# A change to a kernel

A Trainium2 kernel in raw Bass. Each change is traced through the code before it is run; then its result is given, and at the end why.

## The inputs

From the reference program:

~~~python
D_MODEL = 1024
BATCH = 1
SEQ = 256
DEPTH = 2
CHUNK = 64
Q_BLOCK = 128
N_A_LAYERS = DEPTH // 2
N_B_LAYERS = DEPTH - N_A_LAYERS
CONV_WIDTH = 31
N_HEADS = 8
QK_NOPE_DIM = 128
QK_ROPE_DIM = 64
QK_DIM = QK_NOPE_DIM + QK_ROPE_DIM
V_HEAD_DIM = 128
KV_LORA_RANK = D_MODEL // 4
Q_LORA_RANK = 3 * KV_LORA_RANK // 2
ROPE_THETA = 10000.0
SOFTMAX_SCALE = QK_DIM ** -0.5
N_GROUPS = 4
EXPERTS_PER_GROUP = 8
N_EXPERTS = N_GROUPS * EXPERTS_PER_GROUP
TOP_K_IN_GROUP = 2
D_EXPERT = D_MODEL // 2
EPS = 1e-6
MASK_VALUE = -1e30
kernel_name = "conv_mla_yoco_hier_moe_block"
_drawn_inputs = setup_inputs
def setup_inputs(seed: int = 0) -> dict:
    key = jax.random.key(seed)
    ks = iter(jax.random.split(key, 40))
    def nrm(shape, scale):
        return jax.random.normal(next(ks), shape, jnp.float32) * scale
    def gain(shape):
        return 1.0 + nrm(shape, 0.05)
    D, NA, NB, L = D_MODEL, N_A_LAYERS, N_B_LAYERS, DEPTH
    x = nrm((BATCH, SEQ, D), 1.0)
    offsets = jax.random.randint(next(ks), (BATCH, 1), 0, 64) * CHUNK
    positions = (jnp.arange(SEQ, dtype=jnp.int32)[None, :] + offsets).astype(jnp.int32)
    return {
        "x": x,
        "positions": positions,
        "a_norm_g": gain((NA, D)),
        "a_pw1_w": nrm((NA, D, 2 * D), D ** -0.5),
        "a_pw1_b": nrm((NA, 2 * D), 0.01),
        "a_dw_w": nrm((NA, CONV_WIDTH, D), CONV_WIDTH ** -0.5),
        "a_dw_b": nrm((NA, D), 0.01),
        "a_ln_g": gain((NA, D)),
        "a_ln_b": nrm((NA, D), 0.01),
        "a_pw2_w": nrm((NA, D, D), D ** -0.5),
        "a_pw2_b": nrm((NA, D), 0.01),
        "kv_norm_g": gain((D,)),
        "w_dkv": nrm((D, KV_LORA_RANK), D ** -0.5),
        "kv_latent_g": gain((KV_LORA_RANK,)),
        "w_kr": nrm((D, QK_ROPE_DIM), D ** -0.5),
        "w_ukv": nrm((KV_LORA_RANK, N_HEADS * (QK_NOPE_DIM + V_HEAD_DIM)), KV_LORA_RANK ** -0.5),
        "k_norm_g": gain((QK_DIM,)),
        "b_norm_g": gain((NB, D)),
        "w_dq": nrm((NB, D, Q_LORA_RANK), D ** -0.5),
        "q_latent_g": gain((NB, Q_LORA_RANK)),
        "w_uq": nrm((NB, Q_LORA_RANK, N_HEADS * QK_DIM), Q_LORA_RANK ** -0.5),
        "q_norm_g": gain((NB, QK_DIM)),
        "w_o": nrm((NB, N_HEADS * V_HEAD_DIM, D), (N_HEADS * V_HEAD_DIM) ** -0.5),
        "ffn_norm_g": gain((L, D)),
        "w_group": nrm((L, D, N_GROUPS), D ** -0.5),
        "b_group": nrm((L, N_GROUPS), 0.01),
        "w_router": nrm((L, D, N_EXPERTS), D ** -0.5),
        "b_router": nrm((L, N_EXPERTS), 0.01),
        "w_gate_up": nrm((L, N_EXPERTS, D, 2 * D_EXPERT), D ** -0.5),
        "w_down": nrm((L, N_EXPERTS, D_EXPERT, D), D_EXPERT ** -0.5),
    }
def setup_inputs(seed=0):
    import zlib
    import numpy as np
    out = dict(_drawn_inputs(seed))
    spreads = {}
    factors = {'a_pw1_b': 4.057,
     'a_ln_b': 4.956,
     'a_pw2_b': 2.751,
     'kv_latent_g': 2.836,
     'k_norm_g': 4.324,
     'b_norm_g': 3.982,
     'q_latent_g': 3.818,
     'q_norm_g': 3.104,
     'b_group': 3.074,
     'b_router': 3.521}
    for name, (base, spread) in spreads.items():
        noise = np.random.default_rng([zlib.crc32(name.encode()), seed]).standard_normal(out[name].shape)
        drawn = base * np.exp(spread * noise) if base else spread * noise
        out[name] = jnp.asarray(drawn.astype(out[name].dtype))
    for name, factor in factors.items():
        out[name] = (out[name] * factor).astype(out[name].dtype)
    return out
~~~

## The kernel

This version passes the check below. Parts that the changes do not touch are left out, as marked.

~~~python
from contextlib import ExitStack
import numpy as np
import concourse.bass as bass
from concourse import mybir
ALU = mybir.AluOpType
ACT = mybir.ActivationFunctionType
F32 = mybir.dt.float32
F32R = mybir.dt.float32r
I32 = mybir.dt.int32
AX_X = mybir.AxisListType.X
P = 128
EPS = 1e-6
NEG = 1e30
CAP = 64
# ... lines 15 to 17 left out
GROUPS = 4
SPLIT = 4
def trunk_kernel(nc: bass.Bass, a, out):
    _, S, D = a["x"].shape
    L, NE, _, FF2 = a["w_gate_up"].shape
    F = FF2 // 2
    TT = S // P
    KD = D // P
    KF = F // P
    CW = a["a_dw_w"].shape[1]
# ... lines 28 to 32 left out
    QK = a["k_norm_g"].shape[0]
# ... lines 34 to 37 left out
    NR = GROUPS + NE
    PASSES = -(-S // CAP)
    PAIRS = NE // 2
    HALF = 512
    assert TT == 2 and D == 2 * HALF and NOPE == P and DV == P and PAIR == P and KF * P == F and NE == 32
    with ExitStack() as ctx:
        def sb(name, shape, dt=F32):
            return ctx.enter_context(nc.sbuf_tensor(name, shape, dt))
        def sem(name):
            return ctx.enter_context(nc.semaphore(name))
        bank = [ctx.enter_context(nc.psum_tensor(f"bank{i}", [P, HALF], F32)) for i in range(8)]
        UNIT = 4 * D
# ... lines 50 to 56 stand in the diff
        o3 = o2 + (RQ // P) * H * QK
        w_dkvr_sb = ring[:, 0:o1].rearrange("p (k c) -> p k c", k=KD)
        w_dq_sb = ring[:, o1:o2].rearrange("p (k c) -> p k c", k=KD)
        w_uq_sb = ring[:, o2:o3].rearrange("p (k c) -> p k c", k=RQ // P)
        w_ukv_sb = ring[:, 3 * UNIT:4 * UNIT].rearrange("p (k c) -> p k c", k=RKV // P)
        w_o_sb = ring[:, 4 * UNIT:6 * UNIT].rearrange("p (k c) -> p k c", k=H)
        assert o3 <= 3 * UNIT
        h = sb("h", [P, TT, D])
        xn = sb("xn", [P, TT, D])
        xT = sb("xT", [P, KD, S])
        NC_ = PASSES * NE + 2
        ident = sb("ident", [P, P])
        upto = sb("upto", [P, P])
        ones = sb("ones", [P, P])
# ... lines 71 to 76 stand in the diff
        iota_i = sb("iota_i", [P, CAP], I32)
        iota = sb("iota", [P, CAP])
        iota_m = sb("iota_m", [P, CAP])
        wr = sb("wr", [P, L, KD, NR])
        br = sb("br", [P, L, NR])
        qk_gr = sb("qk_gr", [P, 2, ROPE])
        mask = sb("mask", [P, S])
# ... lines 84 to 92 left out
        rr = sb("rr", [P, 4])
        lg = sb("lg", [P, TT, NR])
        gmx = sb("gmx", [P, TT])
        gex = sb("gex", [P, TT, GROUPS])
# ... lines 97 to 102 left out
        oh1 = sb("oh1", [P, TT, NE])
        oh2 = sb("oh2", [P, TT, NE])
        mx1 = sb("mx1", [P, TT])
        mx2 = sb("mx2", [P, TT])
        eix = sb("eix", [P, TT])
        w1 = sb("w1", [P, TT])
        w2 = sb("w2", [P, TT])
        picked = sb("picked", [P, TT, NE])
        slot = sb("slot", [P, TT, NC_])
        gate = sb("gate", [P, TT, NC_])
        cmx = sb("cmx", [P, 4])
        npairs_i = sb("npairs_i", [P, 1], I32)
# ... lines 115 to 120 left out
        with ExitStack() as dense:
            def dense_sb(name, shape, dt=F32):
                return dense.enter_context(nc.sbuf_tensor(name, shape, dt))
            xT2 = dense_sb("xT2", [P, KD, S])
            arena = dense_sb("arena", [P, 16640])
        with ExitStack() as sparse:
            def moe_sb(name, shape, dt=F32):
                return sparse.enter_context(nc.sbuf_tensor(name, shape, dt))
            x_hi, x_lo = moe_sb("x_hi", [P, TT, D], F32R), moe_sb("x_lo", [P, TT, D], F32R)
            w_hi, w_lo = moe_sb("w_hi", [P, SPLIT, D], F32R), moe_sb("w_lo", [P, SPLIT, D], F32R)
            xs = moe_sb("xs", [P, 2, KD, PAIR], F32R)
            hs = moe_sb("hs", [P, 2, KF, PAIR], F32R)
            pick = moe_sb("pick", [P, TT, PAIR], F32R)
            hid = moe_sb("hid", [P, 2, KF, CAP])
# ... lines 135 to 141 stand in the diff
        def view(offset, *shape):
            n = int(np.prod(shape))
            v = arena[:, offset:offset + n]
            if len(shape) == 1:
                return v
# ... lines 147 to 155 stand in the diff
        pw2_b_row = view(7168, D)
        q_tok = view(0, TT, H * QK)
        q_h = q_tok.rearrange("p t (h c) -> p t h c", h=H)
        k_tok = view(3072, TT, H, NOPE)
        krh = view(5120, TT, H, ROPE)
        qrr = view(6144, TT, H, ROPE)
        v_tok = view(7168, TT, H, DV)
        kTn = view(9216, H, S)
# ... lines 164 to 183 left out
        row_loads = []
# ... lines 185 to 195 left out
        def col(name, k=0, n=1):
            return cols[:, spots[name] + k:spots[name] + k + n]
        def over(ap, n):
            return ap.unsqueeze(2).to_broadcast([P, ap.shape[1], n])
        def sc_junk(i, n):
            return arena[:, 9216 + i * HALF:9216 + i * HALF + n]
        def head_block(n):
# ... lines 203 to 205 left out
            return (dst[0:ROPE if rot else P, 4 * hg:4 * hg + 4, t * P:(t + 1) * P], rot,
                    col("k_gn") if kind == 0 else col("q_gn"))
        def prob_bank(n):
            return (6, 7, 0, 1, 2, 3)[n]
        def prob_block(n):
# ... lines 211 to 234 stand in the diff
        w_c, w_uq, w_ukv, w_o = sem("w_c"), sem("w_uq"), sem("w_ukv"), sem("w_o")
        ang_ready, trig = sem("ang_ready"), sem("trig")
        c_done, csq, crms_ready, cn_ready = sem("c_done"), sem("csq"), sem("crms_ready"), sem("cn_ready")
        ctr_done, cT_ready = sem("ctr_done"), sem("cT_ready")
        kvmm_done, kv_evac, qmm_done, q_evac = sem("kvmm_done"), sem("kv_evac"), sem("qmm_done"), sem("q_evac")
        kss_ready, krms_ready, k_ready = sem("kss_ready"), sem("krms_ready"), sem("k_ready")
        qss_ready, qrms_ready, q_ready = sem("qss_ready"), sem("qrms_ready"), sem("q_ready")
        hd_tr, hd_dve, hd_act = sem("hd_tr"), sem("hd_dve"), sem("hd_act")
        sc_done, smax_ready, exp_done, p_ready = sem("sc_done"), sem("smax_ready"), sem("exp_done"), sem("p_ready")
        ptr_done, pT_dve, pT_act = sem("ptr_done"), sem("pT_dve"), sem("pT_act")
        o_done, o_dve, o_act, wo_done = sem("o_done"), sem("o_dve"), sem("o_act"), sem("wo_done")
        out_done = sem("out_done")
        block = ctx.enter_context(nc.Block())
# ... lines 248 to 256 stand in the diff
                r0 = HALF if u % 3 == 1 else 0
                src = src[bass.ds(ex, 1), r0:r0 + HALF, :].rearrange("e (k p) c -> (e p) k c", p=P)
                sp.dma_start(unit_sb[u], src).then_inc(E[l][f"unit_in{u}"], 16)
            def experts(l, first):
                e = E[l]
# ... lines 262 to 268 stand in the diff
                    for u in range(6):
                        sp.wait_ge(e["lo_ready"], 24 * it - (24 - 4 * (u + 1)))
# ... lines 271 to 282 stand in the diff
            sp.dma_start(w_dkvr_sb[:, :, RKV:RKV + ROPE], a["w_kr"].rearrange("(k p) c -> p k c", p=P)).then_inc(w_c, 16)
            sp.dma_start(w_dq_sb, a["w_dq"][0].rearrange("(k p) c -> p k c", p=P)).then_inc(w_c, 16)
            sp.dma_start(w_uq_sb, a["w_uq"][0].rearrange("(k p) c -> p k c", p=P)).then_inc(w_uq, 16)
            sp.dma_start(w_ukv_sb, a["w_ukv"].rearrange("(k p) c -> p k c", p=P)).then_inc(w_ukv, 16)
            sp.dma_start(w_o_sb, a["w_o"][0].rearrange("(k p) c -> p k c", p=P)).then_inc(w_o, 16)
# ... lines 288 to 295 stand in the diff
            out_t = out[0].rearrange("(t p) d -> p t d", p=P)
            for j in range(4):
                tt, hf = j // 2, j % 2
                sp.wait_ge(h_ready[4], j + 1)
                sp.dma_start(out_t[:, tt, hf * HALF:(hf + 1) * HALF], h[:, tt, hf * HALF:(hf + 1) * HALF]).then_inc(out_done, 16)
            sp.wait_ge(out_done, 64)
        @block.gpsimd
        def _(pool):
            nc.gpsimd.memset(ident[:, :], 0.0).then_inc(zeroed, 1)
            nc.gpsimd.memset(upto[:, :], 1.0).then_inc(zeroed, 1)
            nc.gpsimd.memset(mask[:, :], 0.0).then_inc(zeroed, 1)
            nc.gpsimd.memset(both[:, :], 0.0).then_inc(zeroed, 1)
            pool.wait_ge(zeroed, 4)
            nc.gpsimd.affine_select(out=ident[:, :], in_=ident[:, :], compare_op=ALU.not_equal, fill=1.0, base=0,
                                    pattern=[[-1, P]], channel_multiplier=1).then_inc(const_ready, 1)
            nc.gpsimd.affine_select(out=upto[:, :], in_=upto[:, :], compare_op=ALU.is_ge, fill=0.0, base=0,
                                    pattern=[[1, P]], channel_multiplier=-1).then_inc(const_ready, 1)
            nc.gpsimd.memset(mask[0:CHUNK, S - CHUNK:S], -NEG).then_inc(const_ready, 1)
            nc.gpsimd.memset(ones[:, :], 1.0).then_inc(const_ready, 1)
            nc.gpsimd.memset(mean_w[:, :], 1.0 / D).then_inc(const_ready, 1)
            nc.gpsimd.memset(eps_c[:, :], EPS).then_inc(const_ready, 1)
            nc.gpsimd.memset(slot[:, :, :], -1.0).then_inc(const_ready, 1)
            nc.gpsimd.memset(gate[:, :, :], 0.0).then_inc(const_ready, 1)
            nc.gpsimd.iota(iota_i[:, :], pattern=[[1, CAP]], base=0, channel_multiplier=0).then_inc(const_ready, 1)
            for half in range(2):
                nc.gpsimd.affine_select(out=both[:, :], in_=both[:, :], compare_op=ALU.not_equal, fill=1.0, base=-half * CAP,
                                        pattern=[[-1, CAP]], channel_multiplier=1).then_inc(const_ready, 1)
                pool.wait_ge(const_ready, 10 + half)
            nc.gpsimd.memset(u_sb[:, :, 0:PAD], 0.0).then_inc(u_zero, 1)
            pool.wait_ge(small_in, 16)
# ... lines 326 to 341 stand in the diff
            act.dma_start(pw2_b_row, a["a_pw2_b"].to_broadcast([P, D])).then_inc(small_in, 16)
            for l in range(L):
                act.dma_start(wr[:, l, :, 0:GROUPS], a["w_group"][l].rearrange("(k p) g -> p k g", p=P)).then_inc(small2_in, 16)
                act.dma_start(wr[:, l, :, GROUPS:NR], a["w_router"][l].rearrange("(k p) g -> p k g", p=P)).then_inc(small2_in, 16)
                act.dma_start(br[:, l, 0:GROUPS], a["b_group"][l:l + 1].to_broadcast([P, GROUPS])).then_inc(small2_in, 16)
                act.dma_start(br[:, l, GROUPS:NR], a["b_router"][l:l + 1].to_broadcast([P, NE])).then_inc(small2_in, 16)
            act.dma_start(qk_gr[:, 0, :], a["k_norm_g"][NOPE:QK].unsqueeze(0).to_broadcast([P, ROPE])).then_inc(small2_in, 16)
            act.dma_start(qk_gr[:, 1, :], a["q_norm_g"][0:1, NOPE:QK].to_broadcast([P, ROPE])).then_inc(small2_in, 16)
            act.dma_start(inv_freq[:, :], a["inv_freq"].to_broadcast([P, HR])).then_inc(small2_in, 16)
            act.dma_start(pos_i[:, :], a["positions"][0].rearrange("(t p) -> p t", p=P), allow_slow_non_contiguous=True).then_inc(small2_in, 16)
            def norm(i):
                for t in range(TT):
                    if i == 0:
                        act.wait_ge(x_in, 16)
                        act.wait_ge(const_ready, 11)
                    else:
                        act.wait_ge(h_ready[i], 2 * t + 2)
                    nc.scalar.activation(xn[:, t, :], h[:, t, :], ACT.Square,
                                         accum_out=ss[:, t:t + 1]).then_inc(ssq, 1)
                act.wait_ge(ssq, 2 * i + 2)
# ... lines 362 to 373 stand in the diff
            act.wait_ge(var_done, 1)
            nc.scalar.activation(std_t, bank[1][:, 0:S], ACT.Sqrt, bias=eps_c[:, :]).then_inc(lstd_ready, 1)
            for m in range(KD):
                act.wait_ge(dn_ready, m + 1)
                nc.scalar.activation(cv[:, m, :], cv[:, m, :], ACT.Silu, scale=col("ln_g", m), bias=col("ln_b", m)).then_inc(c_ready, 1)
            def experts(l):
                e = E[l]
# ... lines 381 to 392 stand in the diff
                        if c % 4 == 0:
                            act.wait_ge(e[f"unit_in{c // 4}"], 16 * it + 16)
                        act.wait_ge(e["chunk_free"], 24 * it + c + 1)
                        nc.scalar.copy(w_hi[:, c % SPLIT, :], raw[:, c, :]).then_inc(e["hi_ready"], 1)
                def out_of(banks, dst, wait, n, done):
                    act.wait_ge(e[wait], n)
                    nc.scalar.copy(dst[:, 0:HALF], bank[banks][:, :])
                    nc.scalar.copy(dst[:, HALF:D], bank[banks + 1][:, :]).then_inc(e[done], 1)
                def silu(n):
                    act.wait_ge(e["sum_done"], n)
                    nc.scalar.activation(sil[:, :, :], bank[0][:, 0:KF * CAP].rearrange("p (k c) -> p k c", k=KF),
                                         ACT.Silu).then_inc(e["silu_done"], 1)
                def tokens_high(n):
                    act.wait_ge(e["xtr_done"], n)
                    for b in range(2):
                        ins = nc.scalar.copy(xs[:, :, 4 * b:4 * b + 4, 0:CAP].rearrange("p s k c -> p k s c"),
                                             bank[4 + b][:, :].rearrange("p (k s c) -> p k s c", k=4, s=2))
# ... lines 410 to 415 stand in the diff
                    high(it, 4, 11)
                    out_of(0, u_rows, "chunk_free", SPLIT + 24 * it + 8, "u_ready")
# ... lines 418 to 422 left out
                    out_of(0, u_rows, "chunk_free", SPLIT + 24 * it + 20, "u_ready")
# ... lines 424 to 427 left out
                    nc.scalar.copy(pwT[:, :, :].rearrange("p s t -> p (s t)"), bank[1][:, :]).then_inc(e["pwT_ready"], 1)
# ... lines 429 to 434 left out
            nc.scalar.activation(cos[:, :, :], ang[:, :, :], ACT.Sin, scale=0.5).then_inc(trig, 1)
            for b in range(4):
                act.wait_ge(xT_ready, 8 + b + 1)
                t, kh = b // 2, b % 2
                for j in range(4):
                    k = 4 * kh + j
                    ins = nc.scalar.activation(xT2[:, k, t * P:(t + 1) * P], bank[b][:, j * P:(j + 1) * P], ACT.Copy,
                                               scale=col("b_norm_g", k))
# ... lines 443 to 451 left out
            nc.scalar.activation(rms[:, 0:2], ss[:, 0:2], ACT.Sqrt, scale=1.0 / RKV, bias=eps_c[:, :]).then_inc(crms_ready, 1)
            nc.scalar.activation(rms[:, 2:4], ss[:, 2:4], ACT.Sqrt, scale=1.0 / RQ, bias=eps_c[:, :]).then_inc(crms_ready, 1)
            for i in range(2 * 4):
# ... lines 455 to 458 left out
                nc.scalar.copy(v_tok[:, t, 2 * ch:2 * ch + 2, :], src[:, :, 1, :]).then_inc(kv_evac, 1)
            for i, (ready, got) in enumerate(((kss_ready, krms_ready), (qss_ready, qrms_ready))):
                act.wait_ge(ready, 1)
                nc.scalar.activation(r_h[:, i, :], ss_h[:, i, :], ACT.Sqrt, scale=1.0 / QK, bias=eps_c[:, :]).then_inc(got, 1)
            for n in range(1, 16, 2):
                act.wait_ge(hd_tr, n + 1)
                dst, rot, g = head_block(n)
                if rot:
                    nc.scalar.copy(dst, bank[n % 8][0:ROPE, :].rearrange("p (h q) -> p h q", h=4)).then_inc(hd_act, 1)
                else:
                    nc.scalar.activation(dst, bank[n % 8][:, :].rearrange("p (h q) -> p h q", h=4), ACT.Copy,
                                         scale=g).then_inc(hd_act, 1)
# ... lines 471 to 476 left out
            for n in range(1, 6, 2):
                act.wait_ge(ptr_done, n + 1)
                nc.scalar.copy(prob_block(n), bank[prob_bank(n)][:, :].rearrange("p (a q) -> p a q", a=4)).then_inc(pT_act, 1)
# ... lines 480 to 486 left out
        def _(pe):
            pe.wait_ge(const_ready, 11)
            pe.wait_ge(rows_in, 16 * (len(row_loads) + 1))
# ... lines 490 to 494 left out
            def norm(i):
                for b in range(4):
                    t, kh = b // 2, b % 2
                    pe.wait_ge(xn_ready, 2 * i + t + 1)
                    for j in range(4):
                        k = 4 * kh + j
                        ins = nc.tensor.transpose(bank[b][:, j * P:(j + 1) * P], xn[:, t, k * P:(k + 1) * P], ident[:, :])
                    ins.then_inc(tr_done, 1)
            norm(0)
# ... lines 504 to 520 stand in the diff
            ins.then_inc(mean_done, 1)
            for m in range(KD):
                pe.wait_ge(sq_ready, m + 1)
                ins = nc.tensor.matmul(bank[1][:, 0:S], mean_w[:, :], xT[:, m, :], start=(m == 0), stop=(m == KD - 1))
            ins.then_inc(var_done, 1)
            pe.wait_ge(w_pw2, 16)
            pe.wait_ge(u_ready, KD)
# ... lines 528 to 535 left out
            def experts(l):
                e = E[l]
                norm(1 + 2 * l)
                if l == 0:
                    pe.wait_ge(small2_in, 16 * (4 * L + 4))
                pe.wait_ge(xT_ready, 4 * (2 + 2 * l))
                for t in range(TT):
# ... lines 543 to 555 stand in the diff
                        for i, (t, part) in enumerate(((0, x_hi), (0, x_lo), (1, x_hi), (1, x_lo))):
                            ins = nc.tensor.matmul(bank[4 + b][:, :], pick[:, t, :], part[:, t, b * HALF:(b + 1) * HALF],
                                                   start=(i == 0), stop=(i == 3))
# ... lines 559 to 574 left out
                def add_parts(n):
                    pe.wait_ge(e["u_ready"], n)
# ... lines 577 to 580 left out
                def scatter(j, it, added, base):
# ... lines 582 to 587 left out
                    for s in range(2):
                        ins = nc.tensor.matmul(bank[6 + j % 2][:, :], pwT[:, s, t * P:(t + 1) * P],
                                               y_rows[:, s, hf * HALF:(hf + 1) * HALF], start=(s == 0), stop=(s == 1))
                    ins.then_inc(e["s_done"], 1)
                def gates_across(n):
                    pe.wait_ge(e["pw_ready"], n)
                    for s in range(2):
# ... lines 595 to 604 stand in the diff
                    pe.wait_ge(e["pwT_ready"], it + 1)
                    rows_times(it, xs[:, 0, :, :], 0, 8, 0)
                    scatter(0, it, e["s_added"], 4 * it)
# ... lines 608 to 721 left out
        def _(dve):
            dve_n = [0]
            V = nc.vector
            def link(ins):
                dve_n[0] += 1
                ins.then_inc(dve_step, 1)
# ... lines 728 to 734 stand in the diff
            dve.wait_ge(cols_ready, 1)
            def norm(i, g):
# ... lines 737 to 746 stand in the diff
                for b in range(4):
                    t, kh = b // 2, b % 2
                    dve.wait_ge(tr_done, 4 * i + b + 1)
                    dst = xT[:, 4 * kh:4 * kh + 4, t * P:(t + 1) * P]
                    src = bank[b][:, :].rearrange("p (k q) -> p k q", k=4)
                    if g is None:
                        V.tensor_copy(dst, src).then_inc(xT_ready, 1)
                    else:
# ... lines 755 to 772 stand in the diff
                V.tensor_tensor(cv[:, m, :], cv[:, m, :], bank[0][:, 0:S], ALU.subtract).then_inc(diff_ready, 1)
            dve.wait_ge(lstd_ready, 1)
            link(V.reciprocal(rstd_t, std_t))
            for m in range(KD):
                V.tensor_tensor(cv[:, m, :], cv[:, m, :], rstd_t, ALU.mult).then_inc(dn_ready, 1)
            dve.wait_ge(hb_ready, 2)
            for j in range(4):
                t, hf = j // 2, j % 2
                dve.wait_ge(pw2_done, j + 1)
                V.tensor_tensor(h[:, t, hf * HALF:(hf + 1) * HALF], bank[4 + j][:, :], h[:, t, hf * HALF:(hf + 1) * HALF],
                                ALU.add).then_inc(h_ready[1], 1)
            def experts(l):
# ... lines 785 to 798 stand in the diff
                link(V.tensor_tensor(geq[:, :, :], iota_m[:, 0:G].unsqueeze(1).to_broadcast([P, TT, G]), over(gix[:, :], G), ALU.is_equal))
                link(V.tensor_scalar(geq[:, :, :], geq[:, :, :], NEG, -NEG, ALU.mult, ALU.add))
                link(V.tensor_tensor(em[:, :, :].rearrange("p t (g x) -> p t g x", g=G),
                                     lg[:, :, G:NR].rearrange("p t (g x) -> p t g x", g=G),
                                     geq[:, :, :].unsqueeze(3).to_broadcast([P, TT, G, EG]), ALU.add))
                im = iota_m[:, 0:NE].unsqueeze(1).to_broadcast([P, TT, NE])
                for mx, oh in ((mx1, oh1), (mx2, oh2)):
                    link(V.tensor_reduce(mx[:, :], em[:, :, :], AX_X, ALU.max))
                    link(V.tensor_tensor(eeq[:, :, :], em[:, :, :], over(mx[:, :], NE), ALU.is_equal))
                    link(V.tensor_tensor(eeq[:, :, :], eeq[:, :, :], im, ALU.mult))
                    link(V.tensor_reduce(eix[:, :], eeq[:, :, :], AX_X, ALU.min))
                    link(V.tensor_tensor(oh[:, :, :], im, over(eix[:, :], NE), ALU.is_equal))
# ... lines 811 to 822 stand in the diff
                link(V.tensor_tensor(w2[:, :], w1[:, :], w2[:, :], ALU.mult))
                link(V.tensor_tensor(oh1[:, :, :], oh1[:, :, :], over(w1[:, :], NE), ALU.mult))
                link(V.tensor_tensor(oh2[:, :, :], oh2[:, :, :], over(w2[:, :], NE), ALU.mult))
# ... lines 826 to 832 stand in the diff
                link(ins)
                link(V.tensor_reduce(cmx[:, 0:1], bank[5][:, 2 * NE:3 * NE], AX_X, ALU.max))
# ... lines 835 to 841 stand in the diff
                        V.tensor_tensor(w_lo[:, c % SPLIT, :], raw[:, c, :], w_hi[:, c % SPLIT, :],
                                        ALU.subtract).then_inc(e["lo_ready"], 1)
                def one_hot(n):
                    for s in range(2):
                        for t in range(TT):
                            ins = V.tensor_scalar(pick[:, t, s * CAP:(s + 1) * CAP], iota[:, :],
# ... lines 848 to 864 left out
                def hidden(n, s):
# ... lines 866 to 869 left out
                    V.tensor_copy(hs[:, s, :, 0:CAP], hid[:, s, :, :]).then_inc(e["h_hi"], 1)
                    dve.wait_ge(e["h_hi"], n)
                    V.tensor_tensor(hs[:, s, :, CAP:PAIR], hid[:, s, :, :], hs[:, s, :, 0:CAP], ALU.subtract).then_inc(e["hs_ready"], 1)
                def add_scattered(j, it, added):
                    t, hf = j // 2, j % 2
                    dve.wait_ge(e["s_done"], 4 * it + 1 + j)
                    V.tensor_tensor(h[:, t, hf * HALF:(hf + 1) * HALF], bank[6 + j % 2][:, :],
# ... lines 877 to 889 stand in the diff
                    low(it, 0, 10)
                    add_scattered(0, it, e["s_added"])
                    low(it, 10, 11)
# ... lines 893 to 910 left out
            dve.wait_ge(small2_in, 16 * (4 * L + 4))
# ... lines 912 to 931 left out
            for t in range(TT):
                V.tensor_scalar(ckv_n[:, t, :], bank[4 + t][:, 0:RKV], rr[:, t:t + 1], None, ALU.mult).then_inc(cn_ready, 1)
                V.tensor_copy(kr_raw[:, t, :], bank[4 + t][:, RKV:RKV + ROPE])
                V.tensor_scalar(cq_n[:, t, :], bank[6 + t][:, 0:RQ], rr[:, 2 + t:3 + t], None, ALU.mult).then_inc(cn_ready, 1)
            for n, (dst, b, g, w) in enumerate(((ckvT, 0, "kv_latent_g", 2), (cqT[:, 0:2, :], 1, "q_latent_g", 2),
                                                (cqT[:, 2:3, :], 2, "q_latent_g", 1))):
                dve.wait_ge(ctr_done, n + 1)
                V.tensor_tensor(dst, bank[b][:, 0:w * S].rearrange("p (k q) -> p k q", k=w),
                                over(col(g, 2 if n == 2 else 0, w), S), ALU.mult).then_inc(cT_ready, 1)
# ... lines 941 to 972 left out
            for i in range(6):
                t, ch = i // 3, i % 3
                dve.wait_ge(qmm_done, i + 1)
                V.tensor_copy(q_tok[:, t, ch * HALF:(ch + 1) * HALF], bank[i % 4][:, :]).then_inc(q_evac, 1)
# ... lines 977 to 999 left out
            scale = float(QK) ** -0.5
# ... lines 1001 to 1014 left out
            for t in range(TT):
# ... lines 1016 to 1018 left out
                V.tensor_tensor(s, s, over(sinv[:, t, :], (t + 1) * P), ALU.mult).then_inc(p_ready, 1)
# ... lines 1020 to 1027 left out
            for j in range(4):
                t, hf = j // 2, j % 2
                dve.wait_ge(wo_done, j + 1)
                V.tensor_tensor(h[:, t, hf * HALF:(hf + 1) * HALF], bank[j][:, :], h[:, t, hf * HALF:(hf + 1) * HALF],
                                ALU.add).then_inc(h_ready[3], 1)
# ... lines 1033 to 1056 left out
~~~

## The check

Each version is built for the chip and then run in the instruction-level simulator with its race detector on. The run must end, and the outputs must be finite and agree with the reference within bounds. A version can fail by a data race, a semaphore race, a deadlock, NaN or inf, wrong values, a read of memory that it has not written, or a refusal by the build. The simulator fills memory that was never written with NaN and refuses most reads of bytes that still belong to an earlier tile.

## Change 1, to the kernel above

~~~diff
--- before.py
+++ after.py
@@ -50,7 +50,7 @@
         ring = sb("ring", [P, 6 * UNIT])
         raw = ring[:, :].rearrange("p (c n) -> p c n", n=D)
         unit_sb = [ring[:, u * UNIT:(u + 1) * UNIT].rearrange("p (k c) -> p k c", k=4) for u in range(6)]
-        pw1_sb = [ring[:, u * UNIT:(u + 1) * UNIT].rearrange("p (k c) -> p k c", k=KD) for u in range(4)]
+        pw1_sb = [ring[:, i * UNIT // 2:(i + 1) * UNIT // 2].rearrange("p (k c) -> p k c", k=KD) for i in range(KD)]
         pw2_sb = ring[:, 4 * UNIT:6 * UNIT].rearrange("p (k c) -> p k c", k=KD)
         o1 = KD * (RKV + ROPE)
         o2 = o1 + KD * RQ
@@ -71,6 +71,7 @@
         both = sb("both", [P, CAP])
         mean_w = sb("mean_w", [P, P])
         eps_c = sb("eps_c", [P, 1])
+        warm = sb("warm", [P, 1])
         rows = sb("rows", [P, P])
         cols = sb("cols", [P, P])
         dwT = sb("dwT", [P, KD, CW])
@@ -135,7 +136,6 @@
             sil = moe_sb("sil", [P, KF, CAP])
             pw = moe_sb("pw", [P, 2, TT, PAIR])
             pwT = moe_sb("pwT", [P, 2, S])
-            gain = moe_sb("gain", [P, D])
         xg = xn[:, 0, :]
         u_rows = xn[:, 1, :]
         y_rows = xT[:, :, :].rearrange("p k c -> p (k c)").rearrange("p (s d) -> p s d", s=2)
@@ -147,9 +147,13 @@
             if len(shape) == 2:
                 return v.rearrange("p (a b) -> p a b", b=shape[1])
             return v.rearrange("p (a b c) -> p a b c", b=shape[1], c=shape[2])
+        gain = view(15360, D)
         u_sb = view(0, KD, PAD + S)
         cv = view(2560, KD, S)
         sg = view(4608, 2, S)
+        N_PE = 2
+        def diag(i):
+            return view(8192 + i * P, P) if i < 56 else xT2[:, :, :].rearrange("p k c -> p (k c)")[:, (i - 56) * P:(i - 55) * P]
         std_t = view(5120, S)
         rstd_t = view(5376, S)
         dw_rows = view(6144, D)
@@ -211,24 +215,27 @@
             if n < 2:
                 return pT0[:, 4 * n:4 * n + 4, :]
             return pT1[:, 2 * (n - 2):2 * (n - 2) + 2, :, :].rearrange("p h k q -> p (h k) q")
-        x_in, w_pw1 = sem("x_in"), [sem(f"w_pw1_{i}") for i in range(4)]
+        x_in, w_pw1 = sem("x_in"), [sem(f"w_pw1_{i}") for i in range(KD)]
         w_pw2 = sem("w_pw2")
         rows_in, small_in, small2_in = sem("rows_in"), sem("small_in"), sem("small2_in")
-        zeroed, const_ready, const_f = sem("zeroed"), sem("const_ready"), sem("const_f")
+        zeroed, const_ready = sem("zeroed"), sem("const_ready")
         cols_tr, cols_ready = sem("cols_tr"), sem("cols_ready")
-        dve_step, act_step = sem("dve_step"), sem("act_step")
+        dve_step = sem("dve_step")
         ssq, rms_ready, xn_ready, tr_done, xT_ready = sem("ssq"), sem("rms_ready"), sem("xn_ready"), sem("tr_done"), sem("xT_ready")
         h_ready = [sem(f"h_ready{i}") for i in range(5)]
         xT2_ready = sem("xT2_ready")
         pw1_done, sg_ready, u_ready, u_zero = sem("pw1_done"), sem("sg_ready"), sem("u_ready"), sem("u_zero")
+        tap_done, diag_ready, pe_conv_done = sem("tap_done"), sem("diag_ready"), sem("pe_conv_done")
         conv_done, mean_done, diff_ready = sem("conv_done"), sem("mean_done"), sem("diff_ready")
         sq_ready, var_done, lstd_ready, dn_ready = sem("sq_ready"), sem("var_done"), sem("lstd_ready"), sem("dn_ready")
         c_ready, pw2_done, hb_ready = sem("c_ready"), sem("pw2_done"), sem("hb_ready")
+        gain_in, xh_ready, xsplit_ready, logits_done = sem("gain_in"), sem("xh_ready"), sem("xsplit_ready"), sem("logits_done")
+        gexp_in, gexp_ready, eexp_in, eexp_ready = sem("gexp_in"), sem("gexp_ready"), sem("eexp_in"), sem("eexp_ready")
+        mask_ready, pos_done, npairs_ready = sem("mask_ready"), sem("pos_done"), sem("npairs_ready")
         E = []
         for l in range(L):
             E.append({n: sem(f"{n}_{l}") for n in (
-                "gain_in", "xh_ready", "xsplit_ready", "logits_done", "gexp_in", "gexp_ready", "eexp_in", "eexp_ready", "mask_ready",
-                "pos_done", "npairs_ready", "unit_in0", "unit_in1", "unit_in2", "unit_in3", "unit_in4", "unit_in5",
+                "unit_in0", "unit_in1", "unit_in2", "unit_in3", "unit_in4", "unit_in5",
                 "chunk_free", "hi_ready", "lo_ready", "pick_ready", "pw_ready", "g_done", "xg_ready", "xtr_done", "xhi_ready",
                 "xs_ready", "u_ready", "sum_done", "silu_done", "h_prod", "h_hi", "hs_ready", "y_ready",
                 "pwtr_done", "pwT_ready", "s_done", "s_added")})
@@ -248,9 +255,11 @@
         @block.sync
         def _(sp):
             sp.dma_start(h[:, :, :], a["x"][0].rearrange("(t p) d -> p t d", p=P)).then_inc(x_in, 16)
+            sp.wait_ge(rows_in, 16 * (len(row_loads) + 1))
             pw1 = a["a_pw1_w"][0].rearrange("(k p) c -> p k c", p=P)
-            for i, c0 in enumerate((0, D, HALF, D + HALF)):
-                sp.dma_start(pw1_sb[i], pw1[:, :, c0:c0 + HALF]).then_inc(w_pw1[i], 16)
+            for i in range(KD):
+                c0 = (i % 2) * D + (i // 2) * 2 * P
+                sp.dma_start(pw1_sb[i], pw1[:, :, c0:c0 + 2 * P]).then_inc(w_pw1[i], 16)
             sp.dma_start(pw2_sb, a["a_pw2_w"][0].rearrange("(k p) c -> p k c", p=P)).then_inc(w_pw2, 16)
             def unit_dma(l, u, ex):
                 src = a["w_gate_up"][l] if u % 3 < 2 else a["w_down"][l]
@@ -262,7 +271,7 @@
                 for u in range(6):
                     first(u)
                     unit_dma(l, u, u // 3)
-                sp.wait_ge(e["npairs_ready"], 1)
+                sp.wait_ge(npairs_ready, l + 1)
                 n_pairs = sp.value_load(npairs_i[0:1, 0:1], min_val=PAIRS, max_val=PAIRS * PASSES)
                 with sp.Fori(1, n_pairs) as it:
                     ex = (it % PAIRS) * 2
@@ -271,12 +280,11 @@
                         unit_dma(l, u, ex + u // 3)
                 return n_pairs
             def first_after_conv(u):
-                if u == 0:
-                    sp.wait_ge(pw1_done, 4)
-                if u == 2:
-                    sp.wait_ge(pw1_done, 8)
+                if u < 4:
+                    sp.wait_ge(pw1_done, 2 * (u + 1))
                 if u == 4:
                     sp.wait_ge(pw2_done, 4)
+            sp.dma_start(gain, a["ffn_norm_g"][0:1].to_broadcast([P, D])).then_inc(gain_in, 16)
             n0 = experts(0, first_after_conv)
             sp.wait_ge(E[0]["lo_ready"], 24 * n0)
             sp.dma_start(w_dkvr_sb[:, :, 0:RKV], a["w_dkv"].rearrange("(k p) c -> p k c", p=P)).then_inc(w_c, 16)
@@ -288,8 +296,8 @@
             def first_after_attention(u):
                 if u == 0:
                     sp.wait_ge(qmm_done, 6)
-                if u == 3:
                     sp.wait_ge(kvmm_done, 8)
+                    sp.dma_start(gain, a["ffn_norm_g"][1:2].to_broadcast([P, D])).then_inc(gain_in, 16)
                 if u == 4:
                     sp.wait_ge(wo_done, 4)
             experts(1, first_after_attention)
@@ -326,16 +334,8 @@
             pool.wait_ge(xn_ready, 2)
             for t in range(TT):
                 nc.gpsimd.tensor_tensor(h[:, t, :], h[:, t, :], pw2_b_row, ALU.add).then_inc(hb_ready, 1)
-            for l in range(L):
-                pool.wait_ge(h_ready[1 + 2 * l], 4)
-                nc.gpsimd.dma_start(gain[:, :], a["ffn_norm_g"][l:l + 1].to_broadcast([P, D])).then_inc(E[l]["gain_in"], 16)
         @block.scalar
         def _(act):
-            act_n = [0]
-            def link(ins):
-                act_n[0] += 1
-                ins.then_inc(act_step, 1)
-                act.wait_ge(act_step, act_n[0])
             for r, n, ap in row_loads:
                 act.dma_start(rows[r:r + n, :], ap).then_inc(rows_in, 16)
             act.dma_start(dw_rows[0:CW, :], a["a_dw_w"][0]).then_inc(rows_in, 16)
@@ -362,12 +362,18 @@
                 nc.scalar.activation(rms[:, 0:2], ss[:, 0:2], ACT.Sqrt, scale=1.0 / D, bias=eps_c[:, :]).then_inc(rms_ready, 1)
             norm(0)
             act.wait_ge(cols_ready, 1)
+            diags = iter(range(N_PE * CW))
             for m in range(KD):
                 act.wait_ge(pw1_done, m + 1)
                 if m >= 2:
                     act.wait_ge(u_ready, m - 1)
                 nc.scalar.activation(sg[:, m % 2, :], bank[4 + m % 4][:, S:2 * S], ACT.Sigmoid,
                                      bias=col("pw1_b", KD + m)).then_inc(sg_ready, 1)
+                if m in (1, 3, 5):
+                    for _ in range(-(-N_PE * CW // 3)):
+                        if (i := next(diags, None)) is not None:
+                            nc.scalar.activation(diag(i), ident[:, :], ACT.Copy,
+                                                 scale=dwT[:, KD - N_PE + i // CW, i % CW:i % CW + 1]).then_inc(diag_ready, 1)
             for m in range(KD):
                 act.wait_ge(diff_ready, m + 1)
                 nc.scalar.activation(xT[:, m, :], cv[:, m, :], ACT.Square).then_inc(sq_ready, 1)
@@ -381,12 +387,12 @@
                 norm(1 + 2 * l)
                 for t in range(TT):
                     act.wait_ge(xn_ready, 2 * (1 + 2 * l) + t + 1)
-                    nc.scalar.copy(x_hi[:, t, :], xn[:, t, :]).then_inc(e["xh_ready"], 1)
-                act.wait_ge(e["gexp_in"], 1)
-                nc.scalar.activation(gex[:, :, :], gex[:, :, :], ACT.Exp).then_inc(e["gexp_ready"], 1)
-                act.wait_ge(e["eexp_in"], 1)
-                nc.scalar.activation(w2[:, :], w2[:, :], ACT.Exp).then_inc(e["eexp_ready"], 1)
-                act.wait_ge(e["npairs_ready"], 1)
+                    nc.scalar.copy(x_hi[:, t, :], xn[:, t, :]).then_inc(xh_ready, 1)
+                act.wait_ge(gexp_in, l + 1)
+                nc.scalar.activation(gex[:, :, :], gex[:, :, :], ACT.Exp).then_inc(gexp_ready, 1)
+                act.wait_ge(eexp_in, l + 1)
+                nc.scalar.activation(w2[:, :], w2[:, :], ACT.Exp).then_inc(eexp_ready, 1)
+                act.wait_ge(npairs_ready, l + 1)
                 n_pairs = act.value_load(npairs_i[0:1, 0:1], min_val=PAIRS, max_val=PAIRS * PASSES)
                 def high(it, first, last):
                     for c in range(first, last):
@@ -410,6 +416,7 @@
                     ins.then_inc(e["xhi_ready"], 1)
                 out_of(4, xg, "g_done", 1, "xg_ready")
                 tokens_high(1)
+                nc.scalar.activation(warm[:, :], eps_c[:, :], ACT.Silu)
                 with act.Fori(0, n_pairs) as it:
                     high(it, 0, 4)
                     out_of(2, y_rows[:, 1, :], "chunk_free", SPLIT + 24 * it, "y_ready")
@@ -504,17 +511,25 @@
             pe.wait_ge(cols_ready, 1)
             pe.wait_ge(xT_ready, 4)
             for m in range(KD):
-                if m % 4 == 0:
-                    pe.wait_ge(w_pw1[2 * (m // 4)], 16)
-                    pe.wait_ge(w_pw1[2 * (m // 4) + 1], 16)
+                if m % 2 == 0:
+                    pe.wait_ge(w_pw1[m], 16)
+                    pe.wait_ge(w_pw1[m + 1], 16)
                 if m >= 4:
                     pe.wait_ge(u_ready, m - 3)
                 for part in range(2):
                     for k in range(KD):
                         ins = nc.tensor.matmul(bank[4 + m % 4][:, part * S:(part + 1) * S],
-                                               pw1_sb[2 * (m // 4) + part][:, k, (m % 4) * P:(m % 4 + 1) * P],
+                                               pw1_sb[2 * (m // 2) + part][:, k, (m % 2) * P:(m % 2 + 1) * P],
                                                xT[:, k, :], start=(k == 0), stop=(k == KD - 1))
                 ins.then_inc(pw1_done, 1)
+            for i in range(N_PE * CW):
+                m, w = KD - N_PE + i // CW, i % CW
+                if w == 0:
+                    pe.wait_ge(u_ready, m + 1)
+                pe.wait_ge(diag_ready, i + 1)
+                ins = nc.tensor.matmul(bank[2 + i // CW][:, 0:S], diag(i), u_sb[:, m, w:w + S], start=(w == 0), stop=(w == CW - 1))
+                if w == CW - 1:
+                    ins.then_inc(pe_conv_done, 1)
             for m in range(KD):
                 pe.wait_ge(conv_done, m + 1)
                 ins = nc.tensor.matmul(bank[0][:, 0:S], mean_w[:, :], cv[:, m, :], start=(m == 0), stop=(m == KD - 1))
@@ -543,13 +558,13 @@
                     for k in range(KD):
                         ins = nc.tensor.matmul(bank[4][:, t * CAP:t * CAP + NR], xT[:, k, t * P:(t + 1) * P], wr[:, l, k, :],
                                                start=(k == 0), stop=(k == KD - 1))
-                ins.then_inc(e["logits_done"], 1)
-                pe.wait_ge(e["mask_ready"], 1)
+                ins.then_inc(logits_done, 1)
+                pe.wait_ge(mask_ready, l + 1)
                 nc.tensor.matmul(bank[5][:, 0:NE], upto[:, :], picked[:, 0, :], start=True, stop=True)
                 nc.tensor.matmul(bank[5][:, NE:2 * NE], ones[:, :], picked[:, 0, :], start=True, stop=False)
                 nc.tensor.matmul(bank[5][:, NE:2 * NE], upto[:, :], picked[:, 1, :], start=False, stop=True)
                 nc.tensor.matmul(bank[5][:, 2 * NE:3 * NE], ones[:, :], picked[:, 0, :], start=True, stop=False)
-                nc.tensor.matmul(bank[5][:, 2 * NE:3 * NE], ones[:, :], picked[:, 1, :], start=False, stop=True).then_inc(e["pos_done"], 1)
+                nc.tensor.matmul(bank[5][:, 2 * NE:3 * NE], ones[:, :], picked[:, 1, :], start=False, stop=True).then_inc(pos_done, 1)
                 def gather(n):
                     pe.wait_ge(e["pick_ready"], n)
                     for b in range(2):
@@ -595,10 +610,10 @@
                         for t in range(TT):
                             ins = nc.tensor.transpose(bank[1][:, (2 * s + t) * P:(2 * s + t + 1) * P], pw[:, s, t, :], ident[:, :])
                     ins.then_inc(e["pwtr_done"], 1)
-                pe.wait_ge(e["xsplit_ready"], 2)
+                pe.wait_ge(xsplit_ready, 2 * l + 2)
                 gather(1)
                 tokens_across(1)
-                pe.wait_ge(e["npairs_ready"], 1)
+                pe.wait_ge(npairs_ready, l + 1)
                 n_pairs = pe.value_load(npairs_i[0:1, 0:1], min_val=PAIRS, max_val=PAIRS * PASSES)
                 with pe.Fori(0, n_pairs) as it:
                     pe.wait_ge(e["xs_ready"], it + 1)
@@ -728,7 +743,7 @@
                 dve.wait_ge(dve_step, dve_n[0])
             dve.wait_ge(const_ready, 11)
             link(V.tensor_copy(iota[:, :], iota_i[:, :]))
-            V.tensor_scalar(iota_m[:, :], iota[:, :], -float(CAP), None, ALU.add).then_inc(const_f, 1)
+            V.tensor_scalar(iota_m[:, :], iota[:, :], -float(CAP), None, ALU.add)
             dve.wait_ge(cols_tr, 1)
             V.tensor_copy(cols[:, 0:N_ROWS], bank[7][:, 0:N_ROWS])
             V.tensor_copy(dwT[:, :, :], bank[7][:, P:P + KD * CW].rearrange("p (m w) -> p m w", m=KD)).then_inc(cols_ready, 1)
@@ -737,10 +752,10 @@
                 dve.wait_ge(rms_ready, i + 1)
                 link(V.reciprocal(rr[:, 0:2], rms[:, 0:2]))
                 if g is None:
-                    dve.wait_ge(E[i // 2]["gain_in"], 16)
+                    dve.wait_ge(gain_in, 16 * (i // 2 + 1))
                 for t in range(TT):
                     if g is None:
-                        V.scalar_tensor_tensor(out=xn[:, t, :], in0=h[:, t, :], scalar=rr[:, t:t + 1], in1=gain[:, :],
+                        V.scalar_tensor_tensor(out=xn[:, t, :], in0=h[:, t, :], scalar=rr[:, t:t + 1], in1=gain,
                                                op0=ALU.mult, op1=ALU.mult).then_inc(xn_ready, 1)
                     else:
                         V.tensor_scalar(xn[:, t, :], h[:, t, :], rr[:, t:t + 1], None, ALU.mult).then_inc(xn_ready, 1)
@@ -755,18 +770,35 @@
                         V.tensor_tensor(dst, src, over(col(g, 4 * kh, 4), P), ALU.mult).then_inc(xT_ready, 1)
             norm(0, "a_norm_g")
             dve.wait_ge(u_zero, 1)
-            for m in range(KD):
+            def glu(m):
                 dve.wait_ge(sg_ready, m + 1)
                 V.scalar_tensor_tensor(out=u_sb[:, m, PAD:PAD + S], in0=bank[4 + m % 4][:, 0:S], scalar=col("pw1_b", m),
                                        in1=sg[:, m % 2, :], op0=ALU.add, op1=ALU.mult).then_inc(u_ready, 1)
-                dve.wait_ge(u_ready, m + 1)
-                link(V.tensor_scalar(cv[:, m, :], u_sb[:, m, 0:S], dwT[:, m, 0:1], col("dw_b", m), ALU.mult, ALU.add))
-                for w in range(1, CW):
-                    ins = V.scalar_tensor_tensor(out=cv[:, m, :], in0=u_sb[:, m, w:w + S], scalar=dwT[:, m, w:w + 1],
-                                                 in1=cv[:, m, :], op0=ALU.mult, op1=ALU.add)
-                    if w < CW - 1:
-                        link(ins)
-                ins.then_inc(conv_done, 1)
+            taps = 0
+            for m0 in range(0, KD - N_PE, 2):
+                glu(m0)
+                glu(m0 + 1)
+                dve.wait_ge(u_ready, m0 + 2)
+                for w in range(CW):
+                    if m0 == KD - N_PE - 2 and w == 12:
+                        for m in range(KD - N_PE, KD):
+                            glu(m)
+                    for m in (m0, m0 + 1):
+                        if w == 0:
+                            ins = V.tensor_scalar(cv[:, m, :], u_sb[:, m, 0:S], dwT[:, m, 0:1], col("dw_b", m), ALU.mult, ALU.add)
+                        else:
+                            dve.wait_ge(tap_done, taps - 1)
+                            ins = V.scalar_tensor_tensor(out=cv[:, m, :], in0=u_sb[:, m, w:w + S], scalar=dwT[:, m, w:w + 1],
+                                                         in1=cv[:, m, :], op0=ALU.mult, op1=ALU.add)
+                        if w < CW - 1:
+                            ins.then_inc(tap_done, 1)
+                            taps += 1
+                        else:
+                            ins.then_inc(conv_done, 1)
+            for i in range(N_PE):
+                m = KD - N_PE + i
+                dve.wait_ge(pe_conv_done, i + 1)
+                V.tensor_scalar(cv[:, m, :], bank[2 + i][:, 0:S], col("dw_b", m), None, ALU.add).then_inc(conv_done, 1)
             dve.wait_ge(mean_done, 1)
             dve.wait_ge(conv_done, KD)
             for m in range(KD):
@@ -785,14 +817,14 @@
                 e = E[l]
                 norm(1 + 2 * l, None)
                 for t in range(TT):
-                    dve.wait_ge(e["xh_ready"], t + 1)
-                    V.tensor_tensor(x_lo[:, t, :], xn[:, t, :], x_hi[:, t, :], ALU.subtract).then_inc(e["xsplit_ready"], 1)
+                    dve.wait_ge(xh_ready, 2 * l + t + 1)
+                    V.tensor_tensor(x_lo[:, t, :], xn[:, t, :], x_hi[:, t, :], ALU.subtract).then_inc(xsplit_ready, 1)
                 G = GROUPS
-                dve.wait_ge(e["logits_done"], 1)
+                dve.wait_ge(logits_done, l + 1)
                 link(V.tensor_tensor(lg[:, :, :], bank[4][:, 0:TT * CAP].rearrange("p (t c) -> p t c", t=TT)[:, :, 0:NR],
                                      br[:, l, :].unsqueeze(1).to_broadcast([P, TT, NR]), ALU.add))
                 link(V.tensor_reduce(gmx[:, :], lg[:, :, 0:G], AX_X, ALU.max))
-                V.tensor_tensor(gex[:, :, :], lg[:, :, 0:G], over(gmx[:, :], G), ALU.subtract).then_inc(e["gexp_in"], 1)
+                V.tensor_tensor(gex[:, :, :], lg[:, :, 0:G], over(gmx[:, :], G), ALU.subtract).then_inc(gexp_in, 1)
                 link(V.tensor_tensor(geq[:, :, :], lg[:, :, 0:G], over(gmx[:, :], G), ALU.is_equal))
                 link(V.tensor_tensor(geq[:, :, :], geq[:, :, :], iota_m[:, 0:G].unsqueeze(1).to_broadcast([P, TT, G]), ALU.mult))
                 link(V.tensor_reduce(gix[:, :], geq[:, :, :], AX_X, ALU.min))
@@ -811,12 +843,12 @@
                     if mx is mx1:
                         link(V.scalar_tensor_tensor(out=em[:, :, :], in0=oh[:, :, :], scalar=-2 * NEG, in1=em[:, :, :],
                                                     op0=ALU.mult, op1=ALU.add))
-                V.tensor_tensor(picked[:, :, :], oh1[:, :, :], oh2[:, :, :], ALU.add).then_inc(e["mask_ready"], 1)
-                V.tensor_tensor(w2[:, :], mx2[:, :], mx1[:, :], ALU.subtract).then_inc(e["eexp_in"], 1)
-                dve.wait_ge(e["gexp_ready"], 1)
+                V.tensor_tensor(picked[:, :, :], oh1[:, :, :], oh2[:, :, :], ALU.add).then_inc(mask_ready, 1)
+                V.tensor_tensor(w2[:, :], mx2[:, :], mx1[:, :], ALU.subtract).then_inc(eexp_in, 1)
+                dve.wait_ge(gexp_ready, l + 1)
                 link(V.tensor_reduce(gsm[:, :], gex[:, :, :], AX_X, ALU.add))
                 link(V.reciprocal(gw[:, :], gsm[:, :]))
-                dve.wait_ge(e["eexp_ready"], 1)
+                dve.wait_ge(eexp_ready, l + 1)
                 link(V.tensor_scalar(w1[:, :], w2[:, :], 1.0, None, ALU.add))
                 link(V.reciprocal(w1[:, :], w1[:, :]))
                 link(V.tensor_tensor(w1[:, :], w1[:, :], gw[:, :], ALU.mult))
@@ -826,7 +858,7 @@
                 link(V.tensor_tensor(oh1[:, :, :], oh1[:, :, :], oh2[:, :, :], ALU.add))
                 for q in range(PASSES):
                     V.tensor_copy(gate[:, :, q * NE:(q + 1) * NE], oh1[:, :, :])
-                dve.wait_ge(e["pos_done"], 1)
+                dve.wait_ge(pos_done, l + 1)
                 link(V.tensor_tensor(eeq[:, :, :], bank[5][:, 0:TT * NE].rearrange("p (t x) -> p t x", t=TT), picked[:, :, :], ALU.mult))
                 for q in range(PASSES):
                     ins = V.tensor_scalar(slot[:, :, q * NE:(q + 1) * NE], eeq[:, :, :], -1.0 - q * CAP, None, ALU.add)
@@ -835,7 +867,7 @@
                 for q in range(1, PASSES):
                     link(V.tensor_scalar(cmx[:, q:q + 1], cmx[:, 0:1], q * CAP + 0.5, float(PAIRS), ALU.is_ge, ALU.mult))
                 link(V.tensor_reduce(cmx[:, 0:1], cmx[:, 1:PASSES], AX_X, ALU.add))
-                V.tensor_scalar(npairs_i[:, :], cmx[:, 0:1], float(PAIRS), None, ALU.add).then_inc(e["npairs_ready"], 1)
+                V.tensor_scalar(npairs_i[:, :], cmx[:, 0:1], float(PAIRS), None, ALU.add).then_inc(npairs_ready, 1)
                 def low(it, first, last):
                     for c in range(first, last):
                         dve.wait_ge(e["hi_ready"], 24 * it + c + 1)
@@ -877,13 +909,13 @@
                                     h[:, t, hf * HALF:(hf + 1) * HALF], ALU.add).then_inc(added, 1)
                 dve.wait_ge(dve_step, dve_n[0])
                 one_hot(0)
-                dve.wait_ge(e["logits_done"], 1)
+                dve.wait_ge(logits_done, l + 1)
                 V.memset(y_rows[:, 0, :], 0.0).then_inc(e["y_ready"], 1)
                 V.memset(pwT[:, :, :], 0.0).then_inc(e["pwT_ready"], 1)
                 V.memset(bank[2][:, :], 0.0)
                 V.memset(bank[3][:, :], 0.0)
                 V.memset(sil[:, 0, 0:1], 0.0).then_inc(e["chunk_free"], SPLIT)
-                dve.wait_ge(e["npairs_ready"], 1)
+                dve.wait_ge(npairs_ready, l + 1)
                 n_pairs = dve.value_load(npairs_i[0:1, 0:1], min_val=PAIRS, max_val=PAIRS * PASSES)
                 tokens_low(1)
                 with dve.Fori(0, n_pairs) as it:
~~~

### Trace

1. Hunks in order.
- `pw1_sb`: 8 pieces of UNIT//2 = 2048 floats in `ring`.
- `warm` [P,1] is added.
- `gain` moves from the sparse stack to `view(15360, D)`.
- `diag(i)`: arena 8192 + 128i for i < 56, then `xT2`.
- Semaphores: `w_pw1` grows to 8. `const_f`, `act_step` and the ACT `link` go. `tap_done`, `diag_ready` and `pe_conv_done` appear. Eleven per-layer semaphores become shared ones with layer-based counts.
- SP: waits on `rows_in`, issues 8 pw1 DMAs, releases units differently, and issues the gain DMAs.
- Pool: gain DMAs removed.
- ACT: builds 62 diagonals, adds a warm Silu.
- PE: new w_pw1 waits, 62 convolution matmuls into banks 2 and 3.
- DVE: `glu`, interleaved taps for channel blocks 0 to 5, evacuation of blocks 6 and 7.

2. Do the pw1 pieces match? A piece holds KD*2P = 2048 floats. Piece 2j+part loads columns part*D + 256j. At m=0, PE reads pieces 0 and 1, columns 0:128. At m=5 it reads pieces 4 and 5, columns 128:256. At m=7 it reads pieces 6 and 7. Even m waits for `w_pw1[m]` and `w_pw1[m + 1]`, exactly those two. Unit u covers pieces 2u and 2u+1, last read at m=2u+1, and `sp.wait_ge(pw1_done, 2 * (u + 1))` covers it. Units 4 and 5 keep the pw2 wait.

3. Does gain collide with sparse tensors? Relative to the shared base, the sparse stack is 2048+2048+4096+4096+2048+1024+256+512+256+512+512 = 17408 floats. `arena` begins at 2048, so gain occupies 17408:18432, starting just after `pwT`. The dense end, 2048+16640 = 18688, is unchanged, and `warm` is the only SBUF growth.

4. Is gain safe in time? The first DMA hits arena 15360:16384. Printed convolution views end at 8192, and diagonals 0 to 55 end at 8192+7168 = 15360. The second is issued after `qmm_done` 6 and `kvmm_done` 8. The attention views at lines 164 to 183 are left out, so a later attention use of these bytes cannot be judged here. Readers wait for 16 at i=1 and 32 at i=3. The second DMA follows the first layer's reads through the attention chain, so those thresholds do not mix.

5. Are the diagonals sound? ACT emits 21 at m=1, 21 at m=3 and 20 at m=5, total 62. Slots 56 to 61 use `xT2` columns 0:768. The scale `dwT` is ready by `cols_ready`, `ident` by `const_ready`. PE waits `diag_ready` i+1 for each. Later `x_hi` writes over `xT2` follow pw2, hence follow these PE reads. fp32 SBUF operands are legal.

6. Are banks 2 and 3 free? norm(0) transposes use banks 0 to 3, and PE waits `xT_ready` 4 before pw1. The convolution uses one bank for each block, start at w=0 and stop at w=30. The Trainium skill's PSUM page on `first_mm` clearing a bank is respected, since the groups have separate banks. DVE reads after `pe_conv_done` 1 and 2. Pads are covered transitively, because DVE waits for `u_zero` before `glu`.

7. Can glu deadlock? PE at m=4..7 needs `u_ready` 1..4. ACT at m needs `u_ready` m-1. Pair 0 glu(0), glu(1) needs sg 1 and 2, available without u_ready. glu(3) needs sg at m=3, which needs u_ready 2. Blocks 6 and 7 run at w=12 of the last pair: ACT m=7 needs u_ready 6, already given. PE then gets 7 and 8. No cycle. `conv_done` reaches 6 from taps and 8 from evacuation, as required.

8. Does each tap wait for its accumulator? Pair 0, w=0: block 0 is tap 1, block 1 is tap 2, taps=2. At w=1, block 0 waits 1, its own previous write, then taps=3; block 1 waits 2, correct. A middle trip, w=15: taps=30 on entry, block 0 waits 29, which is its w=14 write; block 1 waits 30. At w=29 the two writes are taps 59 and 60.

9. What happens at w=30? Block 0 waits taps-1 = 59, correct. It takes the `else`: `ins.then_inc(conv_done, 1)`, so `taps` stays 60. Block 1 therefore also waits 59. Its input `cv[:, 1, :]` was written by tap 60. No wait names tap 60 before this read, and `conv_done` 1 is not waited on by DVE here either.

10. Does the same miss recur? Pair 2 begins with taps=60; its w=0 writes are 61 and 62, w=29 writes are 119 and 120, and block 3 at w=30 waits 119. Pair 4 ends with 179 and 180, and block 5 waits 179. Three final accumulations lack the semaphore edge.

11. Does queue order close it? ACT and DVE queues are FIFO, but the Trainium skill's VectorE page says that DRAIN does not make a same-engine read-after-write safe. It also reports that one intervening DVE op removed the stale read on silicon, and block 0's w=30 op does intervene. So values may well be right. That measurement is not a semaphore order, and a detector that follows semaphores has nothing joining tap 60 to its reader. All other printed dependent taps carry exactly such a wait.

12. Shared semaphores: xh reaches 2 then 4, with waits 2l+t+1; xsplit waits 2 and 4; logits, mask, pos, gexp, eexp and npairs wait l+1. xh and xsplit have two increments per layer and the others one, the layers' increments separated by the whole layer, so no wait is met early.

13. Removed pieces: `const_f` has no printed waiter. `iota_m` is read by DVE only, after many later linked DVE steps. ACT's warm Silu reads `eps_c`, ready since const_ready 11, and nobody reads `warm`. The SP `rows_in` wait depends on ACT DMAs that wait for nothing printed.

14. Weighing: the missing wait at w=30 for the odd block of each pair is met on every schedule and comes first. The unseen attention views under the early gain DMA are a lesser doubt. The expected outcome is a data race on `cv[:, 1, :]`; a pass would need the checker to accept one intervening Vector instruction as order.

Verdict before the run: it fails with a data race (chance of passing: 23 in 100).

### Result

The version failed with a data race.

~~~text
RaceCondition: Single-core race (core 0)
READ(arena) without proper synchronization with prior op WRITE(arena) which is DVE instruction #73, but this READ is only synchronized with DVE instructions through #72.
Prior Instruction I-2441 : DVE TensorScalarPtr wait:S[tap_done]>=58 out=[dt.float32@arena_set+2816:[[16640, 128], [1, 256]]] in=[dt.float32@arena_set+315:[[16640, 128], [1, 256]], dt.float32@dwT_set+60:[[248, 128], [1, 1]], dt.float32@arena_set+2816:[[16640, 128], [1, 256]]] op0=AluOpType.mult reverse0=False op1=AluOpType.add reverse1=False apply_transpose=False is_tensor_scalar_addr=False is_scalar_tensor_tensor=True is_tensor_tensor_scan=False negate_second_output=False  update:S[tap_done]++1
Current Instruction I-2445 : DVE TensorScalarPtr wait:S[tap_done]>=59 out=[dt.float32@arena_set+2816:[[16640, 128], [1, 256]]] in=[dt.float32@arena_set+316:[[16640, 128], [1, 256]], dt.float32@dwT_set+61:[[248, 128], [1, 1]], dt.float32@arena_set+2816:[[16640, 128], [1, 256]]] op0=AluOpType.mult reverse0=False op1=AluOpType.add reverse1=False apply_transpose=False is_tensor_scalar_addr=False is_scalar_tensor_tensor=True is_tensor_tensor_scan=False negate_second_output=False  update:S[conv_done]++1
~~~

## Trying a fix

Steps 9 and 10 found it: I-2441 (`dwT` +60, w=29) writes `cv[:, 1, :]` at `arena` +2816 as tap 60; I-2445 (+61, w=30) waits only 59. The odd block at w=30 needs `taps`, in all three pairs; the shared wait line supplies it.

~~~diff
--- before.py
+++ after.py
@@ -788,5 +788,5 @@
                             ins = V.tensor_scalar(cv[:, m, :], u_sb[:, m, 0:S], dwT[:, m, 0:1], col("dw_b", m), ALU.mult, ALU.add)
                         else:
-                            dve.wait_ge(tap_done, taps - 1)
+                            dve.wait_ge(tap_done, taps if w == CW - 1 and m > m0 else taps - 1)
                             ins = V.scalar_tensor_tensor(out=cv[:, m, :], in0=u_sb[:, m, w:w + S], scalar=dwT[:, m, w:w + 1],
                                                          in1=cv[:, m, :], op0=ALU.mult, op1=ALU.add)
~~~

At w=30 the odd blocks now wait for 60, 120 and 180, each the count of their own w=29 write. Those increments come from earlier DVE instructions, so no deadlock arises; every other wait keeps its value. No semaphore or storage is added. The remaining risk is a fault hidden behind the first one, chiefly the second gain DMA into `arena` 15360:16384 against attention views in left-out lines. A pass is likely. Chance of passing: 86 in 100.

The patched version passed the check.

The patched version passes, so the race is gone and no second fault showed in the simulator; it was not run on a chip. The patch cures the fault with the exact completion count, 60, 120 and 180, adds no order beyond each chain's own last write, and gives up no part of the change. The interleaving stays, and the printed lines show no other place to mend. The second gain DMA, which the forecast doubted by a guess at left-out lines, passed unchanged.

## Why change 1 failed

The deciding rule is the detector's, as the message states it: a same-engine read needs a synchronization that covers the write. Before the change, `link` made DVE wait on `dve_step` after each tap that another one read. The Trainium skill's VectorE page says that DRAIN makes no such read safe, but that one intervening DVE op removed the stale read on trn2; one intervenes here, so harm on a chip is unlikely.

The trace in hindsight. The forecast before the first run was right. Step 9 decided it, and the numbers of steps 8 and 10 and step 3's 17408 floats recount. Step 11's doubt, whether an intervening Vector instruction counts as order for the checker, is settled by the message: it does not. Step 4 left open, because of omitted attention lines, whether the second gain DMA meets other views; the patched version keeps that DMA and passes, which clears it for the simulator only.

To carry over. When interleaved accumulator chains share one step counter and wait on a fixed distance behind it, run the last round by hand, where some instructions increment a different semaphore, and compare each wait with the increment of that chain's own last write.
